# A change to a kernel

A Trainium2 kernel in raw Bass. Each change is traced through the code before it is run; then its result is given, and at the end why.

## The inputs

From the reference program:

~~~python
D_MODEL = 1024
BATCH = 1
SEQ = 256
DEPTH = 1
HEAD_DIM = 64
A_GROUPS = 4
A_WIDTH = A_GROUPS * HEAD_DIM
CHUNK = 128
B_HEADS = 6
B_WIDTH = B_HEADS * HEAD_DIM
DIL_PAIRS = ((128, 1), (512, 4), (2048, 16))
C_HEADS_PER_GROUP = 2
C_GROUPS = len(DIL_PAIRS)
C_HEADS = C_GROUPS * C_HEADS_PER_GROUP
C_WIDTH = C_HEADS * HEAD_DIM
C_DILATIONS = tuple(d for (w, d) in DIL_PAIRS for _ in range(C_HEADS_PER_GROUP))
N_OFFSETS = DIL_PAIRS[0][0] // DIL_PAIRS[0][1] + 1
MIX_WIDTH = A_WIDTH + B_WIDTH + C_WIDTH
IN_WIDTH = 2 * A_WIDTH + 3 * B_WIDTH + 3 * C_WIDTH
Q_BLOCK = 128
D_FF = 2816
CONV_WIDTH = 3
ROPE_THETA = 10000.0
EPS = 1e-6
N_MOD = 6
DEPTH_2 = 2
GRID_W = 64
N_HEADS = 16
N_KV_HEADS = 4
HEAD_DIM_2 = D_MODEL // N_HEADS
GROUP = N_HEADS // N_KV_HEADS
ATTN_QKV = N_HEADS * HEAD_DIM_2 + 2 * N_KV_HEADS * HEAD_DIM_2
GLA_HEADS = 4
GLA_DK = D_MODEL // 2 // GLA_HEADS
GLA_DV = D_MODEL // GLA_HEADS
GLA_QK = GLA_HEADS * GLA_DK
GLA_V = GLA_HEADS * GLA_DV
def setup_inputs(seed=0):
    out = dict(first_inputs(seed))
    for name, value in second_inputs(seed + 1).items():
        if name != "x":
            out[name + "_2"] = value
    return out
def setup_inputs(seed=0):
    import zlib
    import numpy as np
    out = dict(_drawn_inputs(seed))
    spreads = {}
    factors = {'g_sgu': 3.627,
     'conv_b': 2.971,
     'attn_q_norm_2': 8.0,
     'attn_k_norm_2': 6.744,
     'gla_b_gate_2': 3.091,
     'gla_out_norm_2': 3.114}
    for name, (base, spread) in spreads.items():
        noise = np.random.default_rng([zlib.crc32(name.encode()), seed]).standard_normal(out[name].shape)
        drawn = base * np.exp(spread * noise) if base else spread * noise
        out[name] = __import__('jax').numpy.asarray(drawn.astype(out[name].dtype))
    for name, factor in factors.items():
        out[name] = (out[name] * factor).astype(out[name].dtype)
    return out
~~~

## The kernel

This version passes the check below. Parts that the changes do not touch are left out, as marked.

~~~python
from contextlib import ExitStack
import numpy as np
import concourse.bass as bass
from concourse import mybir
ALU = mybir.AluOpType
ACT = mybir.ActivationFunctionType
AX = mybir.AxisListType
F32 = mybir.dt.float32
F32R = mybir.dt.float32r
P = 128
D = 1024
S = 256
# ... lines 13 to 17 left out
FF_STEPS = D_FF // S
MLP_STEPS = 4 * D // S
GLA_IN = 3104
CHUNK = KT * S
RAW_SLOTS = 4
SPLIT_SLOTS = 3
SP3 = 3 * P
ADA_BANK = 7
# ... lines 26 to 50 left out
ROWS = [
# ... lines 52 to 87 left out
    out["after"], out["twice"] = np.tile(k > q, (1, TT)), np.tile(1.0 + (k == q), (1, TT))
# ... lines 89 to 95 left out
def weight_stream():
    ada = [("ada", p, q) for p in range(2, 6) for q in range(4)]
    s = []
    for q in range(4):
        s += [("ada", p, q) for p in (1, 0) if q < 2] + [("rows_in", q)]
    for n in range(FIRST_CHUNKS, 11):
        s += [("in", n)] + [ada.pop(0) for _ in range(ADA_BESIDE[n])]
    for n in range(4):
        s += [("out", n)] + [ada.pop(0) for _ in range(ADA_BESIDE_OUT[n])]
    s += [("gate", 0), ("val", 0)] + ada
    for i in range(1, FF_STEPS + 1):
        s += [("gate", i), ("val", i)] if i < FF_STEPS else []
        s += [("down", i - 1)]
    s += [("qkv", n) for n in range(6)]
# ... lines 110 to 115 left out
            s += [("mlp_in", layer, i)] if i < MLP_STEPS else []
            s += [("mlp_out", layer, i - 1)] if i > 0 else []
    return s
STREAM = weight_stream()
LOAD_OF = {key: n for n, key in enumerate(STREAM)}
SPLITS = [key for key in STREAM if key[0] != "ada"]
# ... lines 122 to 130 stand in the diff
        s += {1: [("angles",)], 2: [("sines",)], 3: [("round", 4), ("round_low", 4)]}[q]
    s += [("rows_high", 3, 0), ("rows_high", 3, 1), ("rows_low", 3, 0), ("rows_low", 3, 1),
          ("evict", 0), ("evict", 1), ("rope", 0), ("round", 5), ("evict", 2), ("evict", 3)]
    extra = {4: [("rope", 1), ("rope", 2), ("w_sp",), ("rows", 2), ("rows", 3), ("rows", 4)],
             5: [("win_a", 0), ("win_a", 1)],
             6: [("win_a", 2), ("win_a", 3), ("stick_a", 0), ("stick_a", 1)],
             7: [("win_a", 4), ("win_a", 5), ("v_norm",), ("stick_b", 0), ("stick_b", 1), ("high_in", 9)],
             8: [("gate_mix",), ("mod", 2), ("low_in", 9), ("stick_a", 2), ("stick_a", 3), ("high_in", 10)],
             9: [("stick_a", 4), ("stick_b", 2), ("win_b",), ("stick_b", 3), ("stick_a", 5)],
             10: [("stick_b", 4), ("stick_b", 5), ("win_c", 0), ("win_c", 1), ("split", 1, 0), ("split", 1, 1),
                  ("stick_c", 0), ("win_c", 2), ("win_c", 3), ("win_d", 0), ("stick_c", 1), ("split", 1, 2),
                  ("win_c", 4), ("win_c", 5), ("win_d", 1), ("split", 1, 3), ("stick_c", 2), ("mod", 3),
                  ("win_d", 2), ("split", 1, 4), ("split", 1, 5), ("split", 1, 6), ("split", 1, 7)]}
    for n in range(FIRST_CHUNKS, 11):
        s.append(("in", n))
        s += [ada.pop(0) for _ in range(ADA_BESIDE[n])]
        s += extra.get(n, [])
    s.append(("gains", 1))
    for n in range(4):
        s += [("mod", 4)] if n == 3 else []
        s += [("project", "out", n)] + [ada.pop(0) for _ in range(ADA_BESIDE_OUT[n])]
    s += [("gains", 2), ("ada", 5, 0), ("root", 1), ("quarters", 1), ("ada", 5, 1), ("total", 1), ("ada", 5, 2),
          ("scaled", 1), ("ada", 5, 3)]
    for i in range(FF_STEPS + 1):
        s += [("ff_up", i)] if i < FF_STEPS else []
        s += [("mod", 5), ("gains", 3)] if i == 1 else []
        s += [("down", "down", i - 1)] if i > 0 else []
    s += [("add_down", "down"), ("unscaled", 3)] + [("squares", 2, n) for n in range(4)]
    s += [("qkv", 0), ("quarters", 2), ("qkv", 1, 0), ("sums",), ("qkv", 1, 1), ("k_a", 0), ("k_a", 1),
          ("qkv", 2, 0), ("r_cols", 3), ("k_b", 0), ("k_b", 1), ("q_a", 0), ("values",), ("qkv", 2, 1), ("q_a", 1),
          ("k_c",), ("q_b", 0), ("q_scale", 0), ("qkv", 3, 0), ("q_a", 2), ("att_a", 0), ("att_exps", 0),
          ("qkv", 3, 1), ("q_a", 3), ("att_a", 1), ("att_exps", 1), ("att_scale", 0), ("q_b", 1), ("q_scale", 1),
          ("qkv", 4, 0), ("att_b", 0), ("att_a", 2), ("att_exps", 2), ("q_a", 4), ("att_scale", 1), ("qkv", 4, 1), ("att_o", 0),
          ("att_y", 0), ("att_b", 1), ("q_a", 5), ("att_a", 3), ("att_exps", 3), ("att_scale", 2), ("q_b", 2), ("q_scale", 2),
          ("qkv", 5, 0), ("att_o", 1), ("att_y", 1), ("att_b", 2), ("q_a", 6), ("att_a", 4), ("att_exps", 4), ("att_scale", 3),
          ("qkv", 5, 1), ("q_a", 7), ("att_o", 2), ("att_b", 3), ("q_turn", 6), ("att_scale", 4), ("split", 4, 0), ("split", 4, 1), ("att_y", 2), ("reserve", 4), ("att_a", 5), ("att_exps", 5), ("q_b", 3), ("q_turn", 7),
# ... lines 167 to 172 left out
    for layer in range(2):
        i = 4 + 2 * layer
        if layer == 1:
            s += [("unscaled", 5)] + [("squares", 5, n) for n in range(4)]
            s += [("gla", 0), ("gla", 1, 0), ("quarters", 5), ("gla", 1, 1), ("total", 5)]
# ... lines 178 to 186 left out
            s += [("gla", 12), ("gla_in", 12), ("silu", 6), ("silu", 7), ("head_sum", 2), ("head_sum", 3),
                  ("head_root", 2), ("head_root", 3), ("down", "gla_out", 0), ("head_norm", 2), ("head_norm", 3)]
            s += [("head_gate", j) for j in range(4, 8)] + [("down", "gla_out", 1)] + [("split", 7, k) for k in range(4, 8)]
            s += [("down", "gla_out", 2), ("down", "gla_out", 3), ("add_down", "gla_out")]
        s += [("unscaled", i)] + [("squares", i, n) for n in range(4)] + [("mlp_up", layer, 0), ("quarters", i)]
        s += [("mlp_up", layer, 1, 0), ("total", i), ("mlp_act", layer, 0), ("mlp_up", layer, 1, 1)]
        for n in range(1, MLP_STEPS + 1):
# ... lines 194 to 196 left out
            s += [("down", "mlp_out", layer, n - 1)] if layer == 0 else [("down_rows", n - 1)]
# ... lines 198 to 201 left out
SUMMED = {("down",): 3, ("wo",): 4, ("mlp_out", 0): 5, ("gla_out",): 6}
X_OF_NORM = {3: 2, 4: 4, 5: 5, 6: 6}
SET_OF_NORM = {0: 0, 1: 2, 3: 3, 4: 5, 5: 6, 6: 8}
LAST_USE = {0: ("in", 10), 1: ("out", 3), 2: ("val", FF_STEPS - 1), 3: ("qkv", 5), 4: ("wo", 3),
            5: ("mlp_in", 0, MLP_STEPS - 1), 6: ("gla", 12), 7: ("gla_out", 3), 8: ("mlp_in", 1, MLP_STEPS - 1)}
FIRST_USE = {("out", 0), ("gate", 0), ("qkv", 0), ("mlp_in", 0, 0), ("mlp_in", 1, 0)}
USES = {"in": 0, "out": 1, "gate": 2, "val": 2, "qkv": 3, "gla": 6}
def build(nc, a, out, known):
    marks, banks, counts, sems = {}, {}, {}, {}
    ctx = ExitStack()
    with ctx:
        def sb(name, shape, dt=F32):
            return ctx.enter_context(nc.sbuf_tensor(name, shape, dt))
# ... lines 215 to 218 left out
        def mark(name, *event, by=1):
            counts[name] = counts.get(name, 0) + by
            assert (name, *event) not in marks, (name, event)
            marks[(name, *event)] = (name, counts[name])
            return sem(name), by
# ... lines 224 to 226 left out
        def at(*event):
            name, value = (event[0], 1) if known is None else known[0][event]
            return sem(name), value
        raw = sb("raw", [P, RAW_SLOTS, CHUNK])
        w_hi = sb("w_hi", [P, SPLIT_SLOTS, CHUNK], F32R)
        w_lo = sb("w_lo", [P, SPLIT_SLOTS, CHUNK], F32R)
        const = sb("const", [P, CONST_COLS])
        rows = sb("rows", [P, len(ROWS), P])
        cols = sb("cols", [P, N_COLS])
        mod = sb("mod", [P, 48])
        gain = sb("gain", [P, 4, KT])
        c_rep = sb("c_rep", [P, KT, 32])
        ada = sb("ada", [P, 2, D])
# ... lines 240 to 255 left out
        psum = [ctx.enter_context(nc.psum_tensor(f"psum{b}", [P, 512], F32)) for b in range(8)]
# ... lines 257 to 268 left out
        ring = {"n": 0, "last": {}, "set": range(ADA_BANK), "chunks": 0}
        def evacuated(*job):
            name = "act_read" if known is not None and ("act_read", *job) in known[0] else "dve_read"
            return at(name, *job)
        def take(pe, *job):
            if job[0] == "in":
                b = IN_BANKS[ring["chunks"] % len(IN_BANKS)]
                ring["chunks"] += 1
            else:
                b = ring["set"][ring["n"] % len(ring["set"])]
                ring["n"] += 1
            if b in ring["last"]:
                pe.wait_ge(*evacuated(*ring["last"][b]))
            ring["last"][b] = job
            banks[job] = b
            return psum[b]
        def first_sum(n, m):
            return psum[n][:, m * S:(m + 1) * S]
        def bank(*job):
            return psum[0 if known is None else known[1][job]]
# ... lines 289 to 354 left out
        def _(sp):
# ... lines 356 to 391 left out
            def load_rows(j):
                at_row = 0
                for name, n in ROWS[j].items():
                    if name in ("q_norm", "k_norm"):
                        g = a[f"attn_{name}_2"]
                        for e in range(2):
                            sp.dma_start(rows[at_row:at_row + 1, j, e * HD:(e + 1) * HD], g)\
                                .then_inc(*mark(f"rows{j}_landed", name, e, by=16))
                    else:
# ... lines 401 to 409 left out
                        sp.dma_start(rows[at_row:at_row + n, j, :], v)\
                            .then_inc(*mark(f"rows{j}_landed", name, by=16))
                    at_row += n
            def load_const(part):
                o, n = CONST_PARTS[part]
                sp.dma_start(const[:, o:o + n], a["const"][:, o:o + n]).then_inc(*mark(f"{part}_landed", 0, by=16))
            def load_positions():
                sp.dma_start(pos_i[:, :], a["positions"].broadcast_to([P, S])).then_inc(*mark("pos_landed", 0, by=16))
            def load_mixers():
                load_const("more_const")
                sp.wait_ge(*at("ada_added", 1, 2))
                sp.dma_start(w_sp_r, a["w_sp"][0].rearrange("g t s -> t g s")).then_inc(*mark("w_sp_landed", 0, by=16))
# ... lines 422 to 437 left out
            for n, key in enumerate(STREAM):
                if n in between:
                    between[n]()
                if n >= RAW_SLOTS:
# ... lines 442 to 444 left out
                    else:
                        sp.wait_ge(*at("w_lo", SPLIT_OF[old]))
# ... lines 447 to 474 left out
        def _(act):
            done = {"hi": 0}
            def weights_upto(n):
                while done["hi"] <= min(n, len(SPLITS) - 1):
# ... lines 479 to 481 left out
                    if m >= SPLIT_SLOTS:
                        act.wait_ge(*at("chunk_used", m - SPLIT_SLOTS))
# ... lines 484 to 518 left out
            def quarters(i):
# ... lines 520 to 544 left out
            def setup():
# ... lines 546 to 550 left out
            def ada_sums(p, q):
                if q == 3:
                    act.wait_ge(*at("ada_added", p, 3))
                    if p > 1:
                        act.wait_ge(*(at("job", "mod", p - 2, 3) if p < 4 else at("job", "mod", p - 2)))
                    act.activation(ada[:, p % 2, 0:512], bank("ada", p)[:, :], ACT.Copy).then_inc(*mark("act_read", "ada", p))
            def part(p, q):
                act.wait_ge(*at("ada_added", p, q))
                act.activation(ada[:, p, q * S:q * S + S], bank("ada", p, q)[:, 0:S], ACT.Copy)\
                    .then_inc(*mark("act_read", "ada", p, q))
            def turn_x():
# ... lines 562 to 571 left out
            def root(i):
# ... lines 573 to 579 left out
            def first(q):
                act.wait_ge(*at("dve_read", "mod", 0, q))
# ... lines 582 to 594 left out
            def take_in(n):
                for m in range(2):
                    job = ("in", n, m)
                    t = 2 * n + m
                    if n == IN_U:
                        act.wait_ge(*at("job", "w_sp", 0))
# ... lines 601 to 649 left out
            def ff_up(i):
# ... lines 651 to 664 left out
                for f in range(2):
                    act.wait_ge(*at("job", "val", i, f))
                    if i > 0:
                        act.wait_ge(*at("hidden_lo", "down", i - 1, f))
# ... lines 669 to 675 left out
                for f in range(2):
                    act.wait_ge(*at("ff_product", i, f))
                    if i >= 2 and f == 0:
                        act.wait_ge(*at("chunk_used", SPLIT_OF[("down", i - 2)]))
                    act.activation(a_hi[:, 2 * (i % 2) + f, :], ff_v[:, f, :], ACT.Copy)\
                        .then_inc(*mark("hidden_hi", "down", i, f))
            def down(*key):
# ... lines 683 to 686 left out
            def qkv(n, m=0):
# ... lines 688 to 813 left out
            def finish():
                act.wait_ge(*at("w_lo", len(SPLITS) - 1))
# ... lines 816 to 836 left out
            steps = {"setup": setup, "ada": ada_sums, "turn_x": turn_x, "sines": sines, "root": root, "round": round_first, "part": part, "evict": evict, "first": first, "scaled": scaled,
                     "split": split, "silu": silu, "unscaled": unscaled,
                     "squares": squares, "quarters": quarters, "total": total, "in": take_in, "high_in": high_in, "v_norm": v_norm,
                     "stick_a": stick_a, "stick_b": stick_b, "win_a": win_a, "win_b": win_b, "win_c": win_c,
                     "project": project, "heads_out": heads_out, "ff_up": ff_up, "down": down, "qkv": qkv, "q_a": q_a,
# ... lines 842 to 844 left out
            for step in schedule():
                if step[0] in steps:
                    steps[step[0]](*step[1:])
        @block.vector
        def _(dve):
            done = {"lo": 0}
            def weights_lo_upto(n):
                while done["lo"] <= min(n, len(SPLITS) - 1):
# ... lines 853 to 857 left out
                    if key[0] == "rows_in":
                        low, full, high = banded(w_lo, m % SPLIT_SLOTS), banded_raw(r % RAW_SLOTS), banded(w_hi, m % SPLIT_SLOTS)
# ... lines 860 to 862 left out
                        dve.tensor_tensor(w_lo[:, m % SPLIT_SLOTS, QK:CHUNK], raw[:, r % RAW_SLOTS, QK:CHUNK],
                                          w_hi[:, m % SPLIT_SLOTS, QK:CHUNK].bitcast(F32), ALU.subtract).then_inc(*mark("w_lo", m))
                    else:
                        dve.tensor_tensor(chunk(w_lo, m % SPLIT_SLOTS, key), chunk_raw(r % RAW_SLOTS, key),
                                          chunk(w_hi, m % SPLIT_SLOTS, key).bitcast(F32), ALU.subtract)\
                            .then_inc(*mark("w_lo", m))
# ... lines 869 to 871 left out
            def take_in(n):
# ... lines 873 to 876 left out
            def down(*key):
# ... lines 878 to 880 left out
            def qkv(n, m=0):
                if n == 0:
                    dve.wait_ge(*at("late_const_landed", 0))
                if m == (1 if n == 3 else 0):
                    ahead(("qkv", n))
# ... lines 886 to 924 left out
                                             op0=ALU.mult, op1=ALU.mult).then_inc(*mark("r_eps", 0))
                    dve.wait_ge(*at("r_eps", 0))
                    dve.reciprocal(r_eps[:, TT:2 * TT], r_eps[:, 0:TT]).then_inc(*mark("r_eps", 1))
            def columns(j):
                dve.wait_ge(*at("job", "rows", j))
                o = COL_AT[next(iter(ROWS[j]))]
# ... lines 931 to 936 stand in the diff
                for j in range(1, 4, 2):
                    dve.wait_ge(*at("job", "x", j))
                    dve.tensor_copy(x_t[:, 2 * j:2 * j + 2, :], bank("x", j)[:, :].rearrange("p (k s) -> p k s", k=2))\
                        .then_inc(*mark("dve_read", "x", j))
                    for k in (2 * j, 2 * j + 1):
                        same(("x_new", 0, k), ("dve_read", "x", j))
            def angles():
# ... lines 944 to 954 left out
                for j, part in enumerate(TWO_PI):
                    dve.wait_ge(*at("reduce", 3 + j))
                    dve.scalar_tensor_tensor(out=angle[:, 4, :], in0=angle[:, 5, :], scalar=-part,
# ... lines 958 to 967 left out
            def mask_w_sp():
                dve.wait_ge(*at("more_const_landed", 0))
                for g in range(4):
                    dve.wait_ge(*at("job", "w_sp", 0))
                    dve.tensor_tensor(w_sp_t[:, g, :], bank("w_sp", 0)[:, g * P:(g + 1) * P], cst("upto"), ALU.mult)\
                        .then_inc(*(mark("dve_read", "w_sp", 0) if g == 3 else mark("w_sp_masked", g)))
            def modulation(p, q=None):
                if q is not None:
                    dve.wait_ge(*at("job", "mod", p, q))
                    o = KT * p + 2 * q
                    groups = bank("mod", p, q)[:, 0:S:32].rearrange("p (b g) -> p b g", g=4)
                    dve.tensor_reduce(mod[:, o:o + 2], groups, AX.X, ALU.add).then_inc(*mark("mod_summed", p, q))
                    dve.wait_ge(*at("mod_summed", p, q))
                    dve.wait_ge(*at("cols", 1))
                    dve.tensor_tensor(mod[:, o:o + 2], mod[:, o:o + 2], col("b_ada", o, 2), ALU.add)\
                        .then_inc(*mark("dve_read", "mod", p, q))
                    return
                dve.wait_ge(*at("job", "mod", p))
                sums = mod[:, KT * p:KT * p + KT].rearrange("p (h b) -> p b h", h=2)
                bias = col("b_ada", KT * p, KT).rearrange("p (h b) -> p b h", h=2)
                groups = bank("mod", p)[:, 0:512:32].rearrange("p (b k h) -> p b h k", k=2, h=2)
                dve.tensor_reduce(sums, groups, AX.X, ALU.add).then_inc(*mark("mod_summed", p))
                dve.wait_ge(*at("mod_summed", p))
                dve.tensor_tensor(sums, sums, bias, ALU.add).then_inc(*mark("dve_read", "mod", p))
            def gains(n, q=0):
                if n == 0:
                    dve.wait_ge(*at("dve_read", "mod", 1, q))
                    k = slice(2 * q, 2 * q + 2)
                    dve.scalar_tensor_tensor(out=gain[:, 0, k], in0=mod[:, KT + 2 * q:KT + 2 * q + 2], scalar=1.0,
                                             in1=col("g_mix", 2 * q, 2), op0=ALU.add, op1=ALU.mult)\
                        .then_inc(*mark("gains", 0, q))
                elif n == 1:
                    dve.wait_ge(*at("dve_read", "mod", 2))
                    dve.tensor_scalar(gain[:, 2, :], mod[:, 16:24], 1.0, None, ALU.add).then_inc(*mark("gains", 1))
                elif n == 2:
                    dve.wait_ge(*at("dve_read", "mod", 4))
                    dve.scalar_tensor_tensor(out=gain[:, 1, :], in0=mod[:, 32:40], scalar=1.0,
                                             in1=col("g_ffn", 0, KT), op0=ALU.add, op1=ALU.mult)\
                        .then_inc(*mark("gains", 2))
                else:
                    dve.wait_ge(*at("dve_read", "mod", 5))
                    dve.tensor_scalar(gain[:, 3, :], mod[:, 40:48], 1.0, None, ALU.add).then_inc(*mark("gains", 3))
                    dve.wait_ge(*at("gains", 3))
# ... lines 1011 to 1013 left out
            def quarter_normed(i, q):
                dve.wait_ge(*at("rstd", i))
                dve.wait_ge(*at("gains", i, q))
                for k in (2 * q, 2 * q + 1):
                    normed(i, k)
            def round_half(q):
                r, m = LOAD_OF[("rows_in", q)], SPLIT_OF[("rows_in", q)]
                dve.wait_ge(*landed(r))
                if m >= SPLIT_SLOTS:
                    dve.wait_ge(*at("chunk_used", m - SPLIT_SLOTS))
                dve.tensor_copy(banded(w_hi, m % SPLIT_SLOTS)[:, :, :, 1, :], banded_raw(r % RAW_SLOTS)[:, :, :, 1, :])\
# ... lines 1025 to 1029 left out
            def low_of_scaled(i, k):
                dve.wait_ge(*at("high", SET_OF_NORM[i], k))
                dve.scalar_tensor_tensor(out=h_lo[:, k, :], in0=y_t[:, k, :], scalar=mod[:, 24 * i + k:24 * i + k + 1],
# ... lines 1033 to 1037 left out
            def scaled(i):
                dve.wait_ge(*at("rstd", i))
                dve.wait_ge(*at("gains", 2 * i))
# ... lines 1041 to 1150 left out
            def project(kind, n):
                i = NEXT_NORM[kind]
                ahead((kind, n), 2 if n >= 2 else 1)
                for m in range(2):
                    k = 2 * n + m
                    dve.wait_ge(*at("job", kind, n, m))
                    if kind == "out":
                        if k == 0:
                            dve.wait_ge(*at("gains", 1))
# ... lines 1160 to 1197 left out
            def mlp_act(layer, i):
                if (layer, i) == (0, 1):
                    dve.memset(ada[:, 0, :], 0.0).then_inc(*mark("w_gate_zero", 0))
# ... lines 1201 to 1265 left out
            def k_a(t):
                dve.wait_ge(*at("job", "qkv", K_CHUNK, t))
                dve.wait_ge(*at("rstd_both", 3))
                dve.tensor_tensor(k_x[:, t, :], bank("qkv", K_CHUNK, t)[:, 0:S], rstd_x[:, :], ALU.mult)\
                    .then_inc(*mark("dve_read", "qkv", K_CHUNK, t))
                same(("k_scaled", t), ("dve_read", "qkv", K_CHUNK, t))
# ... lines 1272 to 1395 left out
            def finish():
                dve.wait_ge(*at("g_last_landed", 0))
                for t in range(TT):
# ... lines 1399 to 1401 left out
                        if half == 0:
                            dve.tensor_scalar(small[:, 68 + t:69 + t], small[:, 64 + t:65 + t], 1.0 / D, EPS, ALU.mult, ALU.add)\
                                .then_inc(*mark("last_bias", t))
                        dve.tensor_tensor(weighted[:, t, r], sum_rows(t, half)[:, :], g_last[:, r], ALU.mult)\
                            .then_inc(*mark("weighted", t, half))
                    dve.wait_ge(*at("weighted", t, 1))
# ... lines 1408 to 1414 stand in the diff
                     "unscaled": unscaled, "sums": sums, "r_cols": r_cols, "rescale": rescale, "heads_out": heads_out,
                     "project": project, "ff_up": ff_up, "mlp_act": mlp_act, "add_down": add_down, "q_b": q_b, "q_turn": q_turn,
                     "k_a": k_a, "k_b": k_b, "k_c": k_c, "att_a": att_a, "att_scale": att_scale,
                     "att_y": att_y, "gla_in": gla_in, "gate": gate, "keys": keys, "mix": mix,
                     "mixed": mixed, "head_norm": head_norm, "head_gate": head_gate, "down_rows": down_rows, "finish": finish}
            for step in schedule():
                if step[0] in steps:
                    steps[step[0]](*step[1:])
        @block.tensor
        def _(pe):
# ... lines 1425 to 1429 left out
            def weights(key):
# ... lines 1431 to 1434 left out
                return n % SPLIT_SLOTS
            def low_weights(key):
                pe.wait_ge(*at("w_lo", SPLIT_OF[key]))
            def used(key, event):
                same(("chunk_used", SPLIT_OF[key]), event)
            def high_by_both(dst, high, both, start):
                pe.matmul(dst, high, both[0], start=start, stop=False, skip_group_check=True)
                return pe.matmul(dst, high, both[1], start=False, stop=False, skip_group_check=True)
            def both_by_high(dst, both, high, start):
                pe.matmul(dst, both[0], high, start=start, stop=False, skip_group_check=True)
                return pe.matmul(dst, both[1], high, start=False, stop=False, skip_group_check=True)
            def crossed(dst, left, right, stop):
                return pe.matmul(dst, left, right, start=False, stop=stop, skip_group_check=True)
            def feature_tile(idx, key, m, midway=None):
# ... lines 1449 to 1456 left out
                for k in range(KT):
                    ins = crossed(dst, wview(w_lo, slot, KT)[:, k, m * P:m * P + P], h_hi[:, k, :], k == KT - 1)
                ins.then_inc(*mark("job", *key, m))
            def token_tile(idx, key, t):
# ... lines 1461 to 1467 left out
                for k in range(KT):
                    ins = crossed(dst, h_hi[:, k, rows_t], wview(w_lo, slot, KT)[:, k, :], k == KT - 1)
                ins.then_inc(*mark("job", *key, t))
            def project_chunk(idx, key, tile=feature_tile, n=2):
                if key in FIRST_USE and tile is feature_tile and n == 2:
# ... lines 1473 to 1480 left out
                    for m in range(n):
                        for k in range(KT):
                            ins = crossed(dst[m], wview(w_lo, slot, KT)[:, k, m * P:m * P + P], h_hi[:, k, :], k == KT - 1)
                        ins.then_inc(*mark("job", *key, m))
                else:
                    for m in range(n):
                        tile(idx, key, m)
                used(key, ("job", *key, n - 1))
            def turn_rows(j):
                n = sum(ROWS[j].values())
                last = list(ROWS[j])[-1]
# ... lines 1492 to 1497 stand in the diff
            def turn_x():
                pe.wait_ge(*at("x_landed", 0))
                for j in range(4):
                    dst = take(pe, "x", j)
                    for kk in range(2):
                        for t in range(TT):
# ... lines 1504 to 1507 left out
            def turn_w_sp():
                pe.wait_ge(*at("w_sp_landed", 0))
                dst = take(pe, "w_sp", 0)
                for g in range(4):
                    ins = pe.transpose(dst[:, g * P:(g + 1) * P], w_sp_r[:, g, :], cst("ident"))
                ins.then_inc(*mark("job", "w_sp", 0))
            def ada_step(p, q):
                r = LOAD_OF[("ada", p, q)]
                dst = psum[ADA_BANK]
                if q == 0:
                    if ADA_BANK in ring["last"]:
                        pe.wait_ge(*evacuated(*ring["last"][ADA_BANK]))
                    ring["last"][ADA_BANK] = ("ada", p)
                    banks[("ada", p)] = ADA_BANK
                pe.wait_ge(*landed(r))
                src = wview(raw, r % RAW_SLOTS, 2)
                for kk in range(2):
                    for half in range(2):
                        g = 32 * (2 * kk + half)
                        ins = pe.matmul(dst[g:g + 32, :], c_rep[:, 2 * q + kk, :], src[:, kk, 512 * half:512 * half + 512],
                                        start=(q == 0), stop=(q == 3), skip_group_check=True)
                ins.then_inc(*mark("ada_added", p, q))
            def part(p, q):
                r = None if q >= 2 else LOAD_OF[("ada", p, q)]
                dst = psum[ADA_BANK]
                if ADA_BANK in ring["last"]:
                    pe.wait_ge(*evacuated(*ring["last"][ADA_BANK]))
                else:
                    pe.wait_ge(*at("c_act", 0))
                ring["last"][ADA_BANK] = ("ada", p, q)
                banks[("ada", p, q)] = ADA_BANK
                pe.wait_ge(*(at(f"early{p}{q}_landed", 0) if q >= 2 else landed(r)))
                src = early_home(p, q) if q >= 2 else wview(raw, r % RAW_SLOTS, KT)
                for j in range(2):
                    for g in range(4):
                        ins = pe.matmul(dst[32 * g:32 * g + 32, 0:S], c_rep[:, 4 * j + g, :], src[:, 4 * j + g, :], start=(j == 0),
                                        stop=(j == 1), skip_group_check=True)
                ins.then_inc(*mark("ada_added", p, q))
            def modulation(p, q=None):
                job = ("mod", p) if q is None else ("mod", p, q)
                pe.wait_ge(*at("act_read", "ada", *job[1:]))
                dst = take(pe, *job)
                first, n = (0, 4) if q is None else (q * S, 2)
                for b in range(n):
                    ins = pe.transpose(dst[:, b * P:(b + 1) * P], ada[:, p % 2, first + b * P:first + (b + 1) * P], cst("ident"))
                ins.then_inc(*mark("job", *job))
            def rows_high(q, j, half=None):
                slot, k = weights(("rows_in", q)), 2 * q + j
                if k == 0:
                    ring["set"] = range(FIRST_CHUNKS, ADA_BANK)
                operand(0, k)
                for n in range(FIRST_CHUNKS) if half is None else (2 * half, 2 * half + 1):
                    if k == 0:
                        if n in ring["last"]:
                            pe.wait_ge(*evacuated(*ring["last"][n]))
                        ring["last"][n] = ("in", n, 1)
# ... lines 1564 to 1566 left out
            def rows_low(q, half):
# ... lines 1568 to 1570 left out
                for n in (2 * half, 2 * half + 1):
                    for j in range(2):
                        for m in range(2):
                            ins = crossed(first_sum(n, m), row_tile(w_lo, slot, j, n, m), h_hi[:, 2 * q + j, :],
# ... lines 1575 to 1577 left out
                if half == 1:
                    if q < 3:
                        ins.then_inc(*mark("added", *key))
                    else:
                        ring["set"] = range(FIRST_CHUNKS - 1, ADA_BANK)
                    used(key, ("added", *key) if q < 3 else ("job", "in", FIRST_CHUNKS - 1, 1))
            def take_in(n):
                project_chunk(0, ("in", n), token_tile if n >= IN_V else feature_tile)
            def gate_mix():
                pe.wait_ge(*at("v_normed", 0))
                pe.wait_ge(*at("dve_read", "w_sp", 0))
                for m in range(2):
                    dst = take(pe, "gated", m)
                    for g in range(2):
                        for t in range(TT):
                            f = (2 * m + g) * HD
                            ins = pe.matmul(dst[64 * g:64 * g + 64, t * P:t * P + P], v_nrm[:, t, f:f + HD],
                                            w_sp_t[:, 2 * m + g, :], start=True, stop=True, skip_group_check=True)
                    ins.then_inc(*mark("job", "gated", m))
            def stick_a(h):
# ... lines 1598 to 1602 left out
                for e in range(2):
                    half = slice(HD * e, HD * e + HD)
                    pe.matmul(dst[e][:, 0:S], k[half, 0:P], q[half, :], start=True, stop=False, skip_group_check=True)
                for e in range(2):
                    half = slice(HD * e, HD * e + HD)
                    pe.matmul(dst[e][:, S:SP3], k[half, P:S], q[half, P:S], start=False, stop=False, skip_group_check=True)\
                        .then_inc(*mark("job", "stick", h + e))
            def stick_b(h):
# ... lines 1611 to 1614 left out
                pe.matmul(dst[:, 0:S], cst("tail"), s[:, 0:S], start=False, stop=False, skip_group_check=True)
                pe.matmul(dst[:, P:S], cst("tail_all"), s[:, S:SP3], start=False, stop=False, skip_group_check=True)
                pe.matmul(dst[:, S:SP3], cst("tail"), s[:, S:SP3], start=False, stop=True, skip_group_check=True)\
                    .then_inc(*mark("stick_tail", h))
            def values_out(dst, m, column, probs):
                for t in range(TT):
                    for e in range(2):
                        c = column + (2 * m + e) * HD
                        prob = probs[e][:, 0:S] if t == 0 else probs[e][:, S:SP3]
                        ins = pe.matmul(dst[HD * e:HD * e + HD, t * P:S], vals[:, t, c:c + HD], prob, start=(t == 0),
                                        stop=(t == 1), skip_group_check=True)
# ... lines 1626 to 1631 left out
            def win_a(h):
# ... lines 1633 to 1638 left out
                for e in range(2):
                    half = slice(HD * e, HD * e + HD)
                    pe.matmul(dst[e][:, P:SP3], q[half, P:S], k[half, :], start=True, stop=True, skip_group_check=True)
                for e in range(2):
                    half = slice(HD * e, HD * e + HD)
                    pe.matmul(dst[e][:, 0:P], q[half, 0:P], k[half, 0:P], start=True, stop=True, skip_group_check=True)\
# ... lines 1645 to 1693 left out
            def down(*key):
                i = key[-1]
                last = i == {"down": FF_STEPS, "mlp_out": MLP_STEPS, "gla_out": 4}[key[0]] - 1
# ... lines 1697 to 1710 left out
                def high_part(k):
                    b = 4 + k // 2
                    if i == 0 and k % 2 == 0 and b in ring["last"]:
                        pe.wait_ge(*evacuated(*ring["last"][b]))
# ... lines 1715 to 1735 left out
            def down_rows(i):
                key, last = ("mlp_out", 1, i), i == MLP_STEPS - 1
# ... lines 1738 to 1768 left out
            def x_into_sums():
                pe.wait_ge(*at("x_new", 6, KT - 1))
                for t in range(TT):
                    for half in range(2):
                        b = 4 + 2 * t + half
                        if b in ring["last"]:
                            pe.wait_ge(*evacuated(*ring["last"][b]))
# ... lines 1776 to 1780 left out
            def heads_out(q, half):
# ... lines 1782 to 1785 left out
                def high_part(o):
                    b = 4 + o // 2
                    first = q < 2 and half == 0 and o % 2 == 0
                    if first and b in ring["last"]:
                        pe.wait_ge(*evacuated(*ring["last"][b]))
# ... lines 1791 to 1814 left out
            def add_down(*key):
                for b in range(4, 8):
                    ring["last"][b] = ("acc", *key, b)
                ring["set"], ring["n"] = range(8), 0
            def qkv(n, m=None):
                if n == 0:
                    pe.wait_ge(*at("late_const_landed", 0))
                if m is None:
                    project_chunk(3, ("qkv", n))
                    return
                (token_tile if n == V_CHUNK else feature_tile)(3, ("qkv", n), m)
                if m == 1:
                    used(("qkv", n), ("job", "qkv", n, 1))
            def still_free(b, *job):
                pe.wait_ge(*evacuated(*ring["last"][b]))
                ring["last"][b] = job
                banks[job] = b
                return psum[b]
            def quarters(i):
                dst = still_free(7, "quarter", i) if i in (4, 6) else take(pe, "quarter", i)
                for r in range(2):
                    for n in range(2 if i == 2 else 1):
                        if n == 1:
                            pe.wait_ge(*at("gain_squares", 0))
                        for g in range(4):
                            k = 4 * r + g
                            pe.wait_ge(*at("square", i, k))
                            ins = pe.matmul(dst[32 * g:32 * g + 32, n * S:(n + 1) * S],
                                            c_rep[:, k, :] if n == 1 else cst("ones")[:, 0:32], work[:, k, :],
                                            start=(r == 0 and n == 0), stop=(r == 1), skip_group_check=True)
                ins.then_inc(*mark("job", "quarter", i))
            def sums():
                pe.wait_ge(*at("act_read", "quarter", 2))
                dst = take(pe, "sum", 2)
                for n in range(2):
                    ins = pe.matmul(dst[:, n * S:(n + 1) * S], cst("ones"), work[:, n, :], start=True, stop=True,
                                    skip_group_check=True)
# ... lines 1852 to 1867 left out
            def q_b(c):
                dst = take(pe, "q_mean", c)
                for e in range(2):
                    t = 2 * c + e
                    pe.wait_ge(*at("act_read", "qkv", 2 + t // 2, t % 2))
                    for n in range(TT):
                        ins = pe.matmul(dst[:, 4 * n + 2 * e:4 * n + 2 * e + 2], q_sq[:, e, n * P:n * P + P],
                                        cst("head_pick"), start=True, stop=True, skip_group_check=True)
# ... lines 1876 to 1880 left out
            def att_a(t):
# ... lines 1882 to 1884 left out
                for n in range(2):
                    half = slice(HD * n, HD * n + HD)
                    for q in range(TT):
                        ins = pe.matmul(dst[n][:, q * S:(q + 1) * S], aq[half, t, q * P:q * P + P], ak[half, t // 4, :],
                                        start=True, stop=True, skip_group_check=True)
# ... lines 1890 to 1899 left out
            def att_o(t):
                pe.wait_ge(*at("act_read", "att_t", t, 1))
                pe.wait_ge(*at("act_read", "qkv", V_CHUNK, 1))
                dst = take(pe, "att_o", t)
                for n in range(2):
                    g = 2 * (t // 4) + n
                    for k in range(TT):
                        ins = pe.matmul(dst[HD * n:HD * n + HD, 0:S], v2[:, k, g * HD:g * HD + HD],
                                        att_pt[:, 2 * (t % 2) + n, k, :], start=(k == 0), stop=(k == TT - 1),
                                        skip_group_check=True)
# ... lines 1910 to 1919 left out
            def logits(pair_of):
# ... lines 1921 to 1925 left out
                for n in range(2):
                    for e, h in enumerate(heads):
                        r = slice(32 * h, 32 * h + 32)
                        ins = pe.matmul(dst[e][:, n * S:(n + 1) * S], w_gate[r, n, h * P:h * P + P], z_t[r, 0, :],
                                        start=True, stop=True, skip_group_check=True)
                        if n == 1:
                            ins.then_inc(*mark("job", "logit", h))
            def mix(h):
                pe.wait_ge(*at("across", h, 1, 1))
                fwd = take(pe, "pair_fwd", h)
                for c, k, q in ((0, ke[:, h, 0, 0:P], qe[:, h, 0, 0:P]), (1, gk[:, h, 0:P], gq[:, h, 0:P]),
                                (2, gk[:, h, P:S], gq[:, h, P:S]), (3, ke[:, h, 0, P:S], qe[:, h, 0, P:S])):
                    ins = pe.matmul(fwd[:, c * P:c * P + P], k, q, start=True, stop=True, skip_group_check=True)
                ins.then_inc(*mark("job", "pair_fwd", h))
                bwd = take(pe, "pair_bwd", h)
                for t in range(TT):
                    ins = pe.matmul(bwd[:, t * P:t * P + P], ke[:, h, 1, t * P:t * P + P],
                                    qe[:, h, 1, t * P:t * P + P], start=True, stop=True, skip_group_check=True)
# ... lines 1944 to 1950 left out
                        ins = pe.matmul(dst[:, 0:S], gv[:, t, h * S + m * P:h * S + m * P + P],
                                        pair[:, h % 2, t, :], start=(t == 0), stop=(t == TT - 1))
                    ins.then_inc(*mark("job", "gla_o", h, m))
            def head_sum(h):
                dst = take(pe, "gla_sum", h)[:, 0:S]
                for m in range(2):
# ... lines 1957 to 1963 stand in the diff
                     "gate_mix": gate_mix, "stick_a": stick_a, "stick_b": stick_b, "stick_c": stick_c,
                     "win_a": win_a, "win_c": win_c, "win_d": win_d, "project": project, "ff_up": ff_up,
                     "mlp_up": mlp_up, "down": down, "reserve": reserve, "heads_out": heads_out, "add_down": add_down,
                     "qkv": qkv, "q_b": q_b, "k_b": k_b,
                     "sums": sums, "quarters": quarters, "total": total, "r_cols": r_cols, "att_a": att_a, "att_b": att_b, "att_o": att_o,
                     "gla": gla, "logits": logits, "mix": mix, "mixed": mixed, "head_sum": head_sum,
                     "down_rows": down_rows, "x_rows": x_into_sums}
            for step in schedule():
                if step[0] in steps:
                    steps[step[0]](*step[1:])
    return marks, banks
_INS = ['x', 'c', 'positions', 'w_ada', 'b_ada', 'g_mix', 'w_in', 'g_sgu', 'w_sp', 'b_sp', 'w_out', 'g_ffn', 'w_up',
# ... lines 1976 to 1978 left out
def kernel(**inputs):
# ... lines 1980 to 1984 left out
    for _ in range(2):
# ... lines 1986 to 1992 left out
~~~

## The check

Each version is built for the chip and then run in the instruction-level simulator with its race detector on. The run must end, and the outputs must be finite and agree with the reference within bounds. A version can fail by a data race, a semaphore race, a deadlock, NaN or inf, wrong values, a read of memory that it has not written, or a refusal by the build. The simulator fills memory that was never written with NaN and refuses most reads of bytes that still belong to an earlier tile. The race detector takes semaphore waits and drains, with what follows from them, as order. Queue order serves between TensorE's matmuls and transposes, except in the row-tile case below; on another engine it does not order a compute instruction's write after an earlier compute instruction's read, whatever the distance. It also counts as data races, when nothing orders them, two engines on one PSUM bank and 32-partition quadrant, reads included; two matmuls from different row tiles of one tiling mode into one bank and quadrant; and two Pool instructions in which different Q7 cores both read or both write the same 16 partitions, the cores being counted from each operand's start partition. A wait on an engine's compute instruction covers its earlier compute instructions. Most reads of SBUF or PSUM bytes last written under another tensor's name are refused, padding included.

## Change 1, to the kernel above

~~~diff
--- before.py
+++ after.py
@@ -122,9 +122,10 @@
 SPLIT_OF = {key: n for n, key in enumerate(SPLITS)}
 def schedule():
     ada = [("ada", p, q) for p in range(2, 6) for q in range(4)]
-    s = [("setup",), ("turn_x",), ("root", 0), ("part", 1, 0), ("quarters", 0), ("rows", 1), ("mod", 1, 0), ("gains", 0, 0),
+    s = [("warm", 0, 22), ("setup",), ("turn_x",), ("root", 0), ("part", 1, 0), ("quarters", 0), ("rows", 1), ("mod", 1, 0), ("gains", 0, 0),
          ("total", 0), ("part", 0, 0), ("normed", 0, 0), ("mod", 0, 0), ("round", 0), ("first", 0), ("round_low", 0)]
     for q in range(1, 4):
+        s += [("warm", 1, 8)] if q == 1 else []
         s += [("part", 1, q), ("rows_high", q - 1, 0), ("part", 0, q), ("mod", 1, q), ("gains", 0, q), ("normed", 0, q),
               ("rows_high", q - 1, 1, 0), ("mod", 0, q), ("rows_high", q - 1, 1, 1), ("round", q), ("first", q), ("rows_low", q - 1, 0), ("rows_low", q - 1, 1),
               ("round_low", q)]
@@ -931,6 +932,9 @@
                 n = sum(ROWS[j].values())
                 dve.tensor_copy(cols[:, o:o + n], bank("rows", j)[:, 0:n]).then_inc(*mark("dve_read", "rows", j))
                 same(("cols", j), ("dve_read", "rows", j))
+            def warm(i, n):
+                if i == 0:
+                    dve.memset(w_lo[:, SPLIT_SLOTS - 1, 0:S + P].bitcast(F32), 0.0).then_inc(*mark("warm_zero", 0))
             def setup():
                 columns(0)
             def turn_x():
@@ -1408,7 +1412,7 @@
                     dve.wait_ge(*at("last_rstd", t))
                     dve.tensor_scalar(y_rows[:, t, 512:D], weighted[:, t, 512:D], small[:, 72 + t:73 + t], None, ALU.mult)\
                         .then_inc(*mark("y_right", t))
-            steps = {"setup": setup, "rows": columns, "angles": angles, "w_sp": mask_w_sp, "in": take_in, "down": down, "qkv": qkv,
+            steps = {"warm": warm, "setup": setup, "rows": columns, "angles": angles, "w_sp": mask_w_sp, "in": take_in, "down": down, "qkv": qkv,
                      "gla": gla, "mlp_up": mlp_up, "mod": modulation, "gains": gains, "normed": quarter_normed, "turn_x": turn_x, "round": lambda n: round_half(n) if n < FIRST_CHUNKS else None, "round_low": round_low, "low_in": low_in, "first": first, "scaled": scaled, "rope": rope,
                      "v_norm": v_norm, "gate_mix": gate_mix, "stick_a": stick_a, "stick_b": stick_b,
                      "stick_c": stick_c, "win_a": win_a, "win_b": win_b, "win_d": win_d, "split": split,
@@ -1492,6 +1496,14 @@
                 pe.wait_ge(*(at(f"rows{j}_landed", last, 1) if last == "k_norm" else at(f"rows{j}_landed", last)))
                 pe.transpose(take(pe, "rows", j)[:, 0:n], rows[0:n, j, :], cst("ident")[0:n, 0:n])\
                     .then_inc(*mark("job", "rows", j))
+            def warm(i, n):
+                pe.wait_ge(*at("warm_zero", 0))
+                if ADA_BANK in ring["last"]:
+                    pe.wait_ge(*evacuated(*ring["last"][ADA_BANK]))
+                zeros = w_lo[:, SPLIT_SLOTS - 1, 0:S + P]
+                for _ in range(n):
+                    pe.matmul(psum[ADA_BANK][:, S:2 * S], zeros[:, 0:P], zeros[:, P:P + S], start=True, stop=True,
+                              skip_group_check=True)
             def setup():
                 pe.wait_ge(*at("const_landed", 0))
                 turn_rows(0)
@@ -1957,7 +1969,7 @@
                     pe.wait_ge(*at("gla_square", h, m))
                     ins = pe.matmul(dst, cst("ones"), gla_sq[:, 2 * (h % 2) + m, :], start=(m == 0), stop=(m == 1))
                 ins.then_inc(*mark("job", "gla_sum", h))
-            steps = {"setup": setup, "rows": turn_rows, "turn_x": turn_x, "w_sp": turn_w_sp, "ada": ada_step, "part": part, "rows_high": rows_high,
+            steps = {"warm": warm, "setup": setup, "rows": turn_rows, "turn_x": turn_x, "w_sp": turn_w_sp, "ada": ada_step, "part": part, "rows_high": rows_high,
                      "rows_low": rows_low,
                      "mod": modulation,
                      "in": take_in,
~~~

### Trace

1. The diff, hunk by hunk.
- Hunk 1: `schedule()` gains `("warm", 0, 22)` as its first step and `("warm", 1, 8)` just before `("part", 1, 1)`.
- Hunk 2: VectorE `warm(0, ...)` memsets `w_lo[:, 2, 0:384]` through `.bitcast(F32)` to 0.0 and marks `warm_zero`, a new semaphore.
- Hunk 3: the VectorE step table gets `"warm"`.
- Hunk 4: TensorE `warm` waits on `warm_zero`, may wait on `evacuated(ring["last"][7])`, then issues n matmuls. `lhsT` is `w_lo[:, 2, 0:128]`, `rhs` is `w_lo[:, 2, 128:384]`, the output is `psum[7][:, 256:512]`. They carry no increment and do not update `ring["last"]`.
- Hunk 5: the TensorE step table gets `"warm"`.

2. Shapes and space. `S + P` = 384 is within `CHUNK = KT * S`. The matmul has K = 128, M = 128, N = 256, and its output lies in one bank. No buffer is added. One semaphore is added; the total cannot be formed from the printed lines.

3. Operand legality. `w_lo` is declared `F32R`, so both warm operands are float32r, written by a memset under a float32 view of the same tensor. Its ordinary writer, `dve.tensor_tensor(chunk(w_lo, ...), ...)`, writes it as `F32R` without a bitcast. Does the build refuse a float32r matmul operand whose writer was typed float32? The Trainium skill does not say. This question stays open as a build risk that no printed line decides. The tensor name is unchanged, so the read is of bytes written under `w_lo`.

4. Semaphore and startup. `warm_zero` is incremented once, to 1, by the first VectorE instruction, which waits on nothing. TensorE waits for ≥ 1 in both warm calls. One increment meets both waits, and no cycle can form. The memset therefore precedes all 30 matmul reads.

5. Bank 7 in warm 0. `ring["last"]` is empty, so there is no second wait and nothing else uses bank 7 yet. Since `ring["last"]` stays untouched, `part(1, 0)` still takes its `else` branch, `pe.wait_ge(*at("c_act", 0))`. ScalarE then reads `bank("ada", 1, 0)[:, 0:S]` after `ada_added 1 0`. That increment sits on a later matmul. The Trainium skill, "TensorE: Matmul & The Clock Gate", states that matmuls start and end in program order, so the 22 warm writes have ended before ScalarE touches the bank.

6. Bank 7 in warm 1. The last bank-7 job before it is `part(0, 0)`, so `ring["last"][7] = ("ada", 0, 0)`. `evacuated` resolves to `act_read ada 0 0`, which ScalarE marks in `part(0, 0)` earlier in its own stream. Other early jobs use `range(ADA_BANK)`, banks 0 to 6. The next ScalarE read of bank 7 waits on `ada_added 1 1`, issued after the eight warm matmuls. Both sides are closed by those two waits.

7. Written bits and row tiles. The Trainium skill, "PSUM — Partial Sum Buffer", states that a `first_mm` matmul clears the bits of the whole bank on the quadrants it writes, and leaves the data. Is a group open in bank 7 at that moment? `part(0, 0)` finished its `j == 1` matmuls earlier, and `part(1, 1)` opens each quadrant g = 0..3 with `start=(j == 0)`. The `rows_high` sums open later, in banks 0 to 3. `ada_step` later starts columns 0:512 with `start=(q == 0)`. No sum is damaged. Warm and `part` both contract over 128 partitions, so the row-tile rule does not apply.

8. The next writer of slot 2. From `weight_stream`, `SPLITS` begins `rows_in 0, 1, 2, 3`, giving m = 0, 1, 2, 3 and slots 0, 1, 2, 0. Slot 2 of `w_lo` is first written for `rows_in 2`, at m = 2. `round_half` writes only `w_hi`, and its `chunk_used` wait applies for m ≥ 3 only. The `banded(w_lo, ...)` write and its waits are among the left-out lines (853 to 857, 860 to 862, 1025 to 1029). So no slot-reuse wait guards m = 2, and the order after the warm reads must come from other VectorE waits.

9. VectorE's order, run by hand. With q = 1: `mod 1 1`, `gains 0 1`, `normed 0 1`, `mod 0 1`, `round 1`, `first 1`, `round_low 1`, `angles`. With q = 2: `mod 1 2`, ..., `mod 0 2`, `round 2`, `first 2`, `round_low 2`. `modulation(1, 1)` on VectorE begins with `dve.wait_ge(*at("job", "mod", 1, 1))`. On TensorE the order is `warm 1`, `part 1 1`, `rows_high 0 0`, `part 0 1`, `mod 1 1`. That mark sits on a transpose issued after the warm matmuls, and a wait on an engine's compute instruction covers its earlier compute instructions. Every VectorE write from `mod 1 1` onward follows all warm reads.

10. Could the slot-2 write come before `mod 1 1`? The candidates are `round 0`, `first 0` and `round_low 0`. The high half of `rows_in 2` that VectorE itself writes is produced in `round_half(2)`, and the low part subtracts `w_hi` of the same slot. A low write for m = 2 ahead of `round 2` would read unwritten `w_hi`, which the passing kernel cannot contain. The write therefore follows `round 2`, which is after `mod 1 1`. For the same reason warm 1 still reads zeros, and its output is never consumed in any case.

11. Write after write on VectorE. The memset and the later low write hit the same bytes on one engine. The chain is memset, `warm_zero`, TensorE wait, the `job mod 1 1` increment, VectorE wait, low write. Semaphores order them throughout. The neighbour after the memset, `columns(0)`, waits on `job rows 0` and writes `cols`, a different tensor.

12. Aliasing. `early_home(p, q)`, for the early ada parts with q ≥ 2, is defined in left-out lines. If it lay in `w_lo` slot 2, its DMA would meet the reads of warm 1 unordered. The printed lines do not show where it lies. `w_sp_r` is loaded only after `ada_added 1 2`, which follows both warm calls on TensorE, so that load is ordered wherever it lands.

13. Weighing. No printed line gives a fault. The riskiest new access is warm 1's read of `w_lo[:, 2, 0:384]` against the low write of `rows_in 2`. It is closed by `dve.wait_ge(*at("job", "mod", p, q))` at p = 1, q = 1. The bank-7 accesses are closed by `evacuated` and `ada_added`. Two points stay undecided. First in time is a build refusal of the float32-typed memset that feeds float32r matmuls, then a possible race with `early_home`. Neither follows from the printed code, so the forecast is a pass with moderate confidence.

Verdict before the run: it passes the check (chance of passing: 60 in 100).

### Result

The version passed the check. It also gave the right result on a Trainium2 chip.

## Why change 1 passed

A near version failed with a data race:

~~~text
PsumBankConflict: PSUM bank conflict (core 0): PE WRITE(psum6) and the earlier DVE READ(psum6) both use PSUM bank 6, partitions 0-31, and nothing orders them: the earlier instruction is DVE instruction #5 and engine PE is only synchronized with DVE instructions through #4.
Prior Instruction I-2049 : DVE TensorCopy wait:S[job]>=7 out=[dt.float32@cols_set+8:[[302, 128], [1, 74]]] in=[dt.float32@psum6_set:[[512, 128], [1, 74]]]  update:S[dve_read]++1
[cut]
~~~

From that version to this one:

~~~diff
--- before.py
+++ after.py
@@ -1499,7 +1499,9 @@
             def warm(i, n):
                 pe.wait_ge(*at("warm_zero", 0))
+                if ADA_BANK in ring["last"]:
+                    pe.wait_ge(*evacuated(*ring["last"][ADA_BANK]))
                 zeros = w_lo[:, SPLIT_SLOTS - 1, 0:S + P]
                 for _ in range(n):
-                    pe.matmul(psum[ADA_BANK - 1][:, S:2 * S], zeros[:, 0:P], zeros[:, P:P + S], start=True, stop=True,
+                    pe.matmul(psum[ADA_BANK][:, S:2 * S], zeros[:, 0:P], zeros[:, P:P + S], start=True, stop=True,
                               skip_group_check=True)
             def setup():
~~~

The riskiest place is the PSUM bank that the warm matmuls write. They carry no increment and leave `ring["last"]` alone, so the bank's regular users must order them. The rule comes from the check and from the Trainium skill, "PSUM — Partial Sum Buffer": two engines on one bank and quadrant collide even at different addresses.

In bank 7 both sides are closed. Before warm 1, `pe.wait_ge(*evacuated(*ring["last"][ADA_BANK]))` waits for `act_read ada 0 0`. After it, ScalarE reads only after `ada_added 1 1`, marked on a later matmul.

The near version wrote `psum[ADA_BANK - 1]`, a ring bank, without that wait. Counting `take` calls gives `rows 0` bank 0, `x` banks 1 to 4, `quarter 0` bank 5 and `rows 1` bank 6. That matches the prior instruction, a 74-column `TensorCopy` from `psum6` after `job` ≥ 7, which is `columns(1)`. The message has TensorE synchronized with VectorE only through instruction #4, one short of that copy, #5. The message is cut before naming the TensorE write. Warm 0 precedes the `rows 1` transpose that the copy waits for, which leaves warm 1, on columns 256:512 against a read of 0:74. Writers that get bank 6 through `take` are protected by the `evacuated` wait inside `take`. The move to bank 7 is what removes this race. The added wait repeats one that TensorE's `modulation(0, 0)` already makes on `act_read ada 0 0` before warm 1. Bank 7 without the added wait: not run.

The trace in hindsight. Step 6 decided it: it resolved `evacuated` to `act_read ada 0 0` and found `ada_added 1 1` on the far side. Steps 5 and 9 closed warm 0 and slot 2 of `w_lo`. 

Steps 8 and 10 rested on left-out lines for the slot-2 low write; step 10 inferred its place without seeing it. Step 12 rested on the unprinted `early_home`.

The result settles both open doubts. The build accepted the float32-view memset feeding float32r matmuls (step 3), and the race detector reported no conflict with `early_home` (step 12). The chip run also gave the right result.

To carry over. When filler matmuls are added outside the bank ring, check the chosen PSUM bank's last reader and next reader, and find the wait that orders each. Unused columns do not protect them, because engines collide by bank and quadrant.
